# A change to a kernel

A Trainium2 kernel in raw Bass. Each change is traced through the code before it is run; then its result is given, and at the end why.

## The inputs

From the reference program:

~~~python
D_MODEL = 2048
BATCH = 1
SEQ = 256
DEPTH = 2
CHUNK = 64
N_MIXERS = 2
Q_BLOCK = 128
MLA_HEADS = 16
QK_NOPE = 128
QK_ROPE = 64
V_HEAD = 128
Q_LORA = 512
KV_LORA = 512
ROPE_THETA = 10000.0
MLA_QK = QK_NOPE + QK_ROPE
MLA_WIDTH = MLA_HEADS * V_HEAD
MLA_IN = Q_LORA + KV_LORA + QK_ROPE + MLA_WIDTH
ML_HEADS = 8
ML_QK = 128
ML_V = 256
ML_QK_WIDTH = ML_HEADS * ML_QK
ML_WIDTH = ML_HEADS * ML_V
CONV_W = 4
ML_IN = 2 * ML_QK_WIDTH + 2 * ML_WIDTH + 2 * ML_HEADS + ML_WIDTH
ALPHA = (2 * DEPTH) ** 0.25
BETA = (8 * DEPTH) ** -0.25
EPS = 1e-6
DEPTH_2 = 1
HEAD_DIM = 128
N_HEADS_A = D_MODEL // 256
N_KV_A = max(1, N_HEADS_A // 4)
N_HEADS_B = D_MODEL // 256
GRID_W = 64
NA_ROWS = 8
NA_COLS = 16
ROPE_AXIS_DIM = HEAD_DIM // 2
D_FF = -(-(8 * D_MODEL) // (3 * 256)) * 256
NORM_EPS = 1e-6
D_IN = sum(IN_SPLITS)
_drawn_inputs = setup_inputs
def setup_inputs(seed=0):
    out = dict(first_inputs(seed))
    for name, value in second_inputs(seed + 1).items():
        if name != "x":
            out[name + "_2"] = value
    return out
def setup_inputs(seed=0):
    import zlib
    import numpy as np
    out = dict(_drawn_inputs(seed))
    spreads = {}
    factors = {'mla_q_norm': 8.0,
     'mla_kv_norm': 8.0,
     'ml_conv_b': 8.0,
     'ml_head_norm': 8.0,
     'b_ada_2': 3.21,
     'norm1_w_2': 8.0,
     'q_norm_w_2': 8.0,
     'k_norm_w_2': 8.0,
     'nat_rpb_2': 8.0,
     'norm2_w_2': 3.644}
    for name, (base, spread) in spreads.items():
        noise = np.random.default_rng([zlib.crc32(name.encode()), seed]).standard_normal(out[name].shape)
        drawn = base * np.exp(spread * noise) if base else spread * noise
        out[name] = __import__('jax').numpy.asarray(drawn.astype(out[name].dtype))
    for name, factor in factors.items():
        out[name] = (out[name] * factor).astype(out[name].dtype)
    return out
~~~

## The kernel

This version passes the check below. Parts that the changes do not touch are left out, as marked.

~~~python
from contextlib import ExitStack
import concourse.bass as bass
from concourse import mybir
import numpy as np
ALU = mybir.AluOpType
ACT = mybir.ActivationFunctionType
AX_X = mybir.AxisListType.X
F32 = mybir.dt.float32
F32R = mybir.dt.float32r
I32 = mybir.dt.int32
P = 128
SEQ = 256
TOK = SEQ // P
D = 2048
KD = D // P
COLS = 1024
HALF = 512
# ... lines 18 to 39 left out
for _name, _n in (("ident", 128), ("inv_freq", 32), ("causal", 256), ("window", 64), ("zeros", PAD_ROWS * N_A * REL_R // 32),
# ... lines 41 to 63 left out
TURN_PLAN = (
    "c:dve kr@0:act krt@0:act krT@0:act z1@1:act cT@0:split8 qr@1:act qn0@0:act qn1@1:act qrT@0:dve kn0@1:dve "
    "kn1@0:act v0@1:act v1@0:act z0@1:act mo0@1:dve mo1@0:dve "
    "ada1a@1:act x1Ta@1:split5 mlq@0:taps8 x1Tb:split4 mlk@1:taps8 mv0:act gates:dve mv1@1:act mo_0:act mo_1:act mz0:act mz1@0:act "
    "yTa:split8 lo0:dve yTb:split8 lo1@1:dve "
    "ada1@0:dve hTa@1:split5 qa:act hTb:split4 kva@1:act qb:act kb:act g1@1:act qaT@1:act kaT@1:act vb@0:act "
    "ga0@1:act ga1@1:act gb0@1:act gb1:act oa0:dve ob0:dve oa1:dve ob1:dve mTa:split4 wo0:dve mTb:split4 wo1@1:dve "
    "ada2@0:dve h2Ta:split5 ffn0:product1 h2Tb@1:split4 ffn1@1:product1").split() \
# ... lines 72 to 88 left out
LAST_BLOCK = {"c": B_Z, "z1": B_QR, "qr": B_QN, "qn0": B_QN + 4, "qn1": B_KN, "kn0": B_KN + 4, "kn1": B_V,
              "v0": B_V + 4, "v1": B_Z0, "z0": B_MO, "mo0": B_MO + 16, "mo1": B_CONV, "mlq": B_CONV + 16,
              "mlk": B_VOZ, "lo0": B_LO + 16, "lo1": B_QA, "qa": B_KVA, "kva": B_QB, "qb": B_KB, "kb": B_VB,
# ... lines 92 to 99 left out
BANKS_BEFORE = {_name: 4 * _n for _n, _name in enumerate(
    ("cT", "x1Ta", "x1Tb", "yTa", "yTb", "hTa", "hTb", "mTa", "mTb", "h2Ta", "h2Tb"))}
# ... lines 102 to 105 left out
ADA_BESIDE = {"z1": 16, "kv": 12, "z0": 16, "mo0": 16, "mo1": 14, "mlq": 0, "mlk": 4, "mv0": 16, "mv1": 16, "mo_0": 16,
              "mo_1": 16, "mz0": 6, "mz1": 6, "lo0": 16, "lo1": 14,
# ... lines 108 to 136 left out
def two_block_kernel(nc, positions, x, xT, pack, const, gate_b, qk_norm, rpbT, mla_w_in, mla_w_qb, mla_w_kvb,
# ... lines 138 to 141 left out
    with ExitStack() as ctx:
        def at(name, kb, shape, dt=F32):
            return nc.alloc_sbuf_tensor_at(name, shape, dt, offset=BASE + int(kb * K))
# ... lines 145 to 151 left out
        X = at("X", 80, [P, TOK, D])
        ada_raw = at("ada_raw", 96, [P, RING, HALF])
        acc_g = at("acc_g", 104, [P, D])
        acc_s = at("acc_s", 112, [P, 2, D])
# ... lines 156 to 161 left out
        row_w = at("row_w", 128, [P, D])
        row_b = at("row_b", 136, [P, D])
        c_tok = at("c_tok", 144, [P, TOK, 2 * LORA])
        z_tok = at("z_tok", 152, [P, TOK, D])
# ... lines 166 to 183 left out
        oz = at("oz", 176.5, [P, TOK, D])
# ... lines 185 to 187 left out
        h_norm = at("h_norm", 160, [P, TOK, D])
        qa_tok = at("qa_tok", 128, [P, TOK, N_A, HD])
        yaL = at("yaL", 128, [P, N_A, SEQ], F32R)
        g_row = at("g_row", 136, [P, D])
# ... lines 192 to 209 left out
        g2_row = at("g2_row", 96, [P, D])
        final_row = at("final_row", 56, [P, D])
        tmp = at("tmp", 200, [P, COLS])
        ident = at("ident", 204, [P, P])
# ... lines 214 to 219 left out
        mvar = at("mvar", 206.4375, [P, TOK, 2])
        ss = at("ss", 206.46875, [P, 32])
        ra = at("ra", 206.59375, [P, 32])
        ry = at("ry", 206.71875, [P, 32])
# ... lines 224 to 247 left out
        causal = at("causal", 134, [P, SEQ])
        G_col = at("G_col", 135, [P, TOK, ML_H])
        E_col = at("E_col", 135.0625, [P, TOK, ML_H])
        dens = at("dens", 135.125, [P, 16])
        dinv = at("dinv", 135.1875, [P, 16])
        cos2 = at("cos2", 144, [P, TOK, HD // 2])
        sin2 = at("sin2", 144.5, [P, TOK, HD // 2])
        qkn = at("qkn", 145, [P, 2, HD])
# ... lines 256 to 261 stand in the diff
        block_done = sem("block_done")
        tiles_turned = sem("tiles_turned")
        turn_done = sem("turn_done")
        tile_split = sem("tile_split")
        taps_done = sem("taps_done")
        product_done = sem("product_done")
        freed_sem = {"act": sem("act_freed"), "dve": sem("dve_freed"), "split": tile_split, "taps": taps_done,
                     "product": product_done}
# ... lines 270 to 275 left out
        def ev(name):
            if name not in events:
                events[name] = sem("e_" + name)
            return events[name]
# ... lines 280 to 292 left out
        M2 = {n: sem(f"ml_{n}") for n in ("prep", "prepc", "st", "bc", "arg", "exp", "w", "pv", "h", "sq", "y",
                                          "hi")}
        def col(name, k):
            o = PACK[name][0] + k
            return pk[:, o:o + 1]
        def complete(name):
            if name in BANKS_BEFORE:
                return tiles_turned, BANKS_BEFORE[name] + 4
# ... lines 301 to 306 stand in the diff
        def landed(n, j):
            two = max(0, min(n + 1, B_DOWN) - B_FFN)
            two = (two + RING - 1 - j) // RING if two > 0 else 0
            return 16 * (n // RING + 1 + two)
        def acc_part(u):
            vec, part = u // 4, (u % 4) * HALF
            if vec in (2, 5):
# ... lines 314 to 320 stand in the diff
        x_starts = (0, 2, 4, 8, 12, KD)
        X_PARTS = len(x_starts) - 1
        def x_part(q):
            return slice(x_starts[q], x_starts[q + 1])
        def gate_up(g):
            return ps[:, g:g + 4 * HALF].rearrange("p (t c n) -> p t c n", t=TOK, c=2)
        block = ctx.enter_context(nc.Block())
        @block.sync
        def _(sp):
# ... lines 330 to 391 left out
            def input_beside(b):
                if b == 1:
                    sp.wait_ge(A1["summed"], MLA_H)
                if 1 <= b < 5:
                    tok, h = divmod(b - 1, 2)
                    load("x", X[:, tok, h * COLS:(h + 1) * COLS], x[0, tok * P:(tok + 1) * P, h * COLS:(h + 1) * COLS])
            blocks(B_MO + 16, 16, mla_w_out[0], COLS, input_beside)
            def first_rows(b):
                if b == 4:
                    sp.wait_ge(block_done, B_CONV)
                if 4 <= b < 8:
                    half_row("rows0", (row_w, row_b)[(b - 4) // 2], (ln_w, ln_b)[(b - 4) // 2], 0, b % 2)
# ... lines 404 to 411 left out
            def second_constants(b):
                if b == 14:
                    sp.wait_ge(tile_split, SPLIT_BASE["yTb"] + 8)
                if b in (14, 17):
                    half_row("rows1", row_w, ln_w, 1, (b - 14) // 3)
                if b in (20, 23):
                    half_row("rows1", row_b, ln_b, 1, (b - 20) // 3)
# ... lines 419 to 455 left out
            for q in range(2):
                sp.wait_ge(ev(f"result{2 * q}"), 1)
                sp.dma_start(out[0, 0:P, q * COLS:(q + 1) * COLS], X[:, 0, q * COLS:(q + 1) * COLS]) \
                  .then_inc(ev("stored"), 16)
            for c in range(2):
                for q in range(2):
                    cols_ = slice(q * COLS + c * HALF, q * COLS + (c + 1) * HALF)
                    sp.wait_ge(ev(f"result{q}"), 2 + c - q)
                    sp.dma_start(out[0, P:2 * P, cols_], X[:, 1, cols_]).then_inc(ev("stored"), 16)
            sp.wait_ge(ev("stored"), 96)
        @block.gpsimd
        def _(pool):
# ... lines 468 to 497 left out
            load("ident", ident[:, :], cst("ident"))
            load("pos", pos_i[:, :], positions)
            load("inv_freq", inv_freq[:, :], cst("inv_freq"))
            init_acc(0, acc_s[:, :, :].rearrange(flat), 0, 2 * D, 8)
# ... lines 502 to 513 left out
            init_acc(1, acc_g[:, :], 2 * D, D, 12)
# ... lines 515 to 527 left out
            pool.wait_ge(*complete("ada1"))
            pool.wait_ge(tile_split, SPLIT_BASE["hTa"] + 5)
            init_acc(2, acc_s[:, :, :].rearrange(flat), 3 * D, 2 * D, 20)
# ... lines 531 to 542 left out
            pool.wait_ge(ev("x_squares"), 9)
# ... lines 544 to 546 left out
        def _(act):
            own = [0]
            def link(ins):
                own[0] += 1
                ins.then_inc(s_act, 1)
                act.wait_ge(s_act, own[0])
            def hi_block(n, j, count):
# ... lines 554 to 556 left out
                nc.scalar.copy(hi[:, j, :], raw[:, j, :]).then_inc(hi_ready, 1)
# ... lines 558 to 596 left out
            def operand_part(names, part, event, gain, shift):
                name = names[part]
                g = grp(name)
# ... lines 600 to 610 left out
            def half_squares(q, event, scratch, toks=range(TOK)):
                for tok in toks:
                    act.wait_ge(ev(event), 2 * q + tok + 1)
                    nc.scalar.activation(scratch(tok, q), X[:, tok, q * COLS:(q + 1) * COLS], ACT.Square,
                                         accum_out=ss[:, 2 * q + tok:2 * q + tok + 1]).then_inc(ev("x_squares"), 1)
            def rms_tile(n, squares):
                act.wait_ge(ev("x_squares"), squares)
                act.wait_ge(ev("rms"), n)
                for q in range(2):
                    c = slice(q * COLS, (q + 1) * COLS)
                    nc.scalar.mul(h_norm[:, 0, c], X[:, 0, c], ry[:, 0:1]).then_inc(ev("h_norm0"), 1)
            def x_hi(q):
                act.wait_ge(ev(f"xT{q}"), 16)
                nc.scalar.copy(XH[:, x_part(q), :], xT_raw[:, x_part(q), :]).then_inc(ev("x_hi"), 1)
            x_hi(0)
            act.wait_ge(ev("w0_half"), 16)
            nc.scalar.copy(hi[:, 0, 0:HALF], raw[:, 0, 0:HALF]).then_inc(ev("hi0_half"), 1)
            act.wait_ge(w_landed[0], 16)
            nc.scalar.copy(hi[:, 0, HALF:COLS], raw[:, 0, HALF:COLS]).then_inc(hi_ready, 1)
# ... lines 630 to 633 left out
            def inputs_before(b):
                if b % RING == 0:
                    x_hi(b // RING + 1)
                if b == 15:
                    act.wait_ge(ev("small1"), 16)
                    nc.scalar.copy(small_parts[:, :, 0, :], small_raw[:, :, :]).then_inc(ev("small_hi"), 1)
# ... lines 640 to 647 left out
            for i in range(4):
                if i >= 2:
                    act.wait_ge(ev("c_squares"), i - 1)
                nc.scalar.activation(tmp[:, (i % 2) * HALF:(i % 2 + 1) * HALF], ps[:, g + i * HALF:g + (i + 1) * HALF],
                                     ACT.Square, accum_out=ss[:, i:i + 1]).then_inc(ev("c_squares"), 1)
            def key_rope_before(b):
                if b == 9:
                    act.wait_ge(*complete("kr"))
                    nc.scalar.copy(krf[:, :], ps[:, grp("kr"):grp("kr") + SEQ]).then_inc(freed_sem["act"], 1)
# ... lines 657 to 660 left out
            for r in range(2):
                rows_ = slice(r * ROPE, (r + 1) * ROPE)
                ins = nc.scalar.copy(krT[rows_, r, :], ps[rows_, g:g + SEQ])
# ... lines 664 to 666 left out
            g = grp("cT")
# ... lines 668 to 688 left out
            def mla_exp(h):
# ... lines 690 to 692 left out
                for blk, (o, nk) in enumerate(MLA_UNITS):
                    u = 2 * h + blk
                    ins = nc.scalar.activation(prob[:, h % 2, o:o + nk], ps[:, mla_score + o:mla_score + o + nk],
                                               ACT.Exp, bias=nmax[:, u:u + 1], accum_out=rsum[:, u:u + 1])
                ins.then_inc(A1["exped"], 1)
            def mla_copy(h):
# ... lines 699 to 701 left out
                nc.scalar.copy(probT[:, :], ps[:, mla_turned:mla_turned + 3 * P]).then_inc(A1["copied"], 1)
            def mla_hi(h):
                act.wait_ge(A1["backed"], h + 1)
                nc.scalar.copy(YH[:, mla_head(h), :], ps[:, mla_back:mla_back + SEQ]).then_inc(A1["hi"], 1)
# ... lines 706 to 708 left out
            for k in range(24):
# ... lines 710 to 713 left out
                if k == 7:
                    act.wait_ge(ev("z0_half"), 1)
                    nc.scalar.copy(z_tok[:, 0, 0:COLS], T("z0", 0)).then_inc(ev("z0_freed0"), 1)
                if k == 8:
                    act.wait_ge(*complete("z0"))
                    nc.scalar.copy(z_tok[:, 1, 0:COLS], T("z0", 1)).then_inc(freed_sem["act"], 1)
# ... lines 720 to 732 left out
            def norm_first(half):
                xs = X[:, 0, half * COLS:(half + 1) * COLS]
                nc.scalar.activation(xs, xs, ACT.Identity, scale=ry[:, 0:1], bias=shift_col[:, 0:1]) \
# ... lines 736 to 738 left out
            turn("ada1a")
            nc.scalar.copy(mods[:, 0, :], columns("ada1a", 0)).then_inc(freed_sem["act"], 1)
# ... lines 741 to 746 left out
            def conv_before(q):
                g = grp(("mlq", "mlk")[q])
# ... lines 749 to 762 left out
            nc.scalar.copy(small_parts[:, :, 0, :], small_raw[:, :, :]).then_inc(ev("small_hi"), 1)
# ... lines 764 to 785 left out
            def heads_before(b):
# ... lines 787 to 790 left out
                if b >= 9 and (b - 9) % 4 == 0:
                    h = (b - 9) // 4
                    for tok in range(TOK):
# ... lines 794 to 797 left out
                        nc.scalar.activation(tmp[:, (u % 4) * ML_V:(u % 4 + 1) * ML_V], h_tok[:, h, tok, :], ACT.Square,
                                             accum_out=ss[:, u:u + 1]).then_inc(M2["sq"], 1)
# ... lines 800 to 804 left out
            for name, k0, b0, b1 in (("yTa", 0, 3, 8), ("yTb", 8, 8, 16)):
                for k in range(0 if k0 else 2, 8):
                    if k % 2 == 0:
                        bank_turned(name, k // 2)
                    o = grp(name) + k * SEQ
                    nc.scalar.mul(XH[:, k0 + k, :], ps[:, o:o + SEQ], col("head_norm", k0 + k)).then_inc(M2["hi"], 1)
                    if k0 == 0 and k == 3:
                        heads_before(37)
                rest_blocks(B_LO, b0, b1)
# ... lines 814 to 828 stand in the diff
            act.wait_ge(freed_sem["dve"], FREED["ada1"][1])
            modulated = (lambda k: A_col[:, k:k + 1], lambda k: mods[:, 0, k:k + 1])
            operand_part(("hTa", "hTb"), 0, "h_full", *modulated)
            rest_blocks(B_QA, 4, 8)
            operand_part(("hTa", "hTb"), 1, "h_full", *modulated)
            rest_blocks(B_QA, 8, 16)
            first4(B_KVA)
            each_tok("qa", lambda t: qa_tok[:, t].rearrange(flat))
# ... lines 837 to 856 left out
            def blk_step(i):
                if i < 32:
# ... lines 859 to 862 left out
                    nc.scalar.activation(prob2[:, i % 3, :], ps[:, o:o + SEQ], ACT.Exp, bias=nmax2[:, i:i + 1],
                                         accum_out=rsum2[:, i:i + 1]).then_inc(A3["exped"], 1)
                if i >= 3 and i % 2 and i < 34:
# ... lines 866 to 869 left out
                    nc.scalar.copy(probT2[:, :, :].rearrange(flat), ps[:, turn_slot:turn_slot + HALF]) \
                      .then_inc(A3["copied"], 1)
                if i >= 4 and i % 2 == 0:
# ... lines 873 to 875 left out
                    nc.scalar.copy(H[:, hh, :], ps[:, value_slot:value_slot + SEQ]).then_inc(A3["hi"], 1)
# ... lines 877 to 903 left out
            for name in ("mTa", "mTb"):
                g = grp(name)
                for k in range(4):
                    k0 = (8 if name == "mTb" else 0) + 2 * k
                    bank_turned(name, k)
                    nc.scalar.copy(XH[:, k0:k0 + 2, :].rearrange(flat), ps[:, g + k * HALF:g + (k + 1) * HALF]) \
# ... lines 910 to 916 left out
            half_squares(0, "x3", lambda t, q: h_norm[:, t, q * COLS:(q + 1) * COLS])
            rest(B_WO + 16, 16)
            scratch = lambda t, q: h_norm[:, t, q * COLS:(q + 1) * COLS]
# ... lines 920 to 926 left out
            act.wait_ge(freed_sem["dve"], FREED["ada2"][1])
# ... lines 928 to 932 left out
            def ffn_hi(p):
                act.wait_ge(ev("ffn_turned"), p + 1)
                g = grp(f"ffn{p}")
                nc.scalar.copy(FH[:, 4 * p:4 * p + 4, :].rearrange(flat), ps[:, g:g + COLS]) \
# ... lines 937 to 957 left out
            for tok in range(TOK):
                if tok == 0:
                    half_squares(1, "x4", lambda t, q: xsq[:, 2 * t + q, :], (tok,))
                else:
                    for c in range(2):
                        act.wait_ge(ev("x4"), 4 + c)
                        nc.scalar.activation(xsq[:, 3, c * HALF:(c + 1) * HALF],
                                             X[:, 1, COLS + c * HALF:COLS + (c + 1) * HALF], ACT.Square,
                                             accum_out=ss[:, 3 * (c + 1):3 * (c + 1) + 1]).then_inc(ev("x_squares"), 1)
                    act.wait_ge(ev("last_weighted"), 1)
                    nc.scalar.mul(X[:, 0, COLS:], X[:, 0, COLS:], ry[:, 0:1]).then_inc(ev("result2"), 1)
                act.wait_ge(ev("rms"), 5 + tok)
                for c in range(tok + 1):
                    cols_ = slice(c * HALF, (c + 1) * HALF) if tok else slice(0, COLS)
                    nc.scalar.mul(X[:, tok, cols_], X[:, tok, cols_], ry[:, tok:tok + 1]).then_inc(ev("result0"), 1)
        @block.vector
        def _(dve):
# ... lines 975 to 981 left out
            def link(ins):
                after(mark(ins))
            def lo_block(n, j):
                dve.wait_ge(hi_ready, n + 1)
                nc.vector.tensor_tensor(lo[:, j, :], raw[:, j, :], hi[:, j, :].bitcast(F32), ALU.subtract) \
# ... lines 987 to 1022 left out
            def turn(name):
                dve.wait_ge(*complete(name))
                return grp(name)
# ... lines 1026 to 1028 left out
            def rsqrt(n, scale, src, event=None, at=0):
                a, y, t = ra[:, at:at + n], ry[:, at:at + n], rt[:, at:at + n]
                if n == 1:
# ... lines 1032 to 1036 left out
                    link(nc.vector.scalar_tensor_tensor(out=y, in0=t, scalar=3.0, in1=y, op0=ALU.subtract,
                                                        op1=ALU.mult))
                    link(nc.vector.scalar_tensor_tensor(out=t, in0=y, scalar=a, in1=y, op0=ALU.mult, op1=ALU.mult))
                    link(nc.vector.scalar_tensor_tensor(out=t, in0=t, scalar=40.0 / 3.0, in1=t, op0=ALU.subtract,
# ... lines 1041 to 1070 left out
            def residual(name, q, between=skip):
                turn(name)
                for tok in range(TOK):
                    xs = X[:, tok, q * COLS:(q + 1) * COLS]
# ... lines 1075 to 1085 left out
            def last_residual(name, tok):
# ... lines 1087 to 1090 left out
                xs = X[:, tok, COLS:]
# ... lines 1092 to 1103 left out
            def split_operand(part, event, n0, first_lo=False):
                for k, n in ((0, 1), (1, 1), (2, 2), (4, 2), (6, 2)) if part == 0 else ((k, 2) for k in range(8, 16, 2)):
# ... lines 1106 to 1111 left out
                    nc.vector.tensor_tensor(l, src, h.bitcast(F32), ALU.subtract).then_inc(tile_split, 1)
# ... lines 1113 to 1115 left out
            def x_lo(q):
                dve.wait_ge(ev("x_hi"), q + 1)
                nc.vector.tensor_tensor(XL[:, x_part(q), :], xT_raw[:, x_part(q), :],
                                        XH[:, x_part(q), :].bitcast(F32), ALU.subtract).then_inc(ev("x_lo"), 1)
            x_lo(0)
            dve.wait_ge(ev("hi0_half"), 1)
            nc.vector.tensor_tensor(lo[:, 0, 0:HALF], raw[:, 0, 0:HALF], hi[:, 0, 0:HALF].bitcast(F32),
                                    ALU.subtract).then_inc(ev("lo0_half"), 1)
            dve.wait_ge(hi_ready, 1)
            nc.vector.tensor_tensor(lo[:, 0, HALF:COLS], raw[:, 0, HALF:COLS], hi[:, 0, HALF:COLS].bitcast(F32),
                                    ALU.subtract).then_inc(lo_ready, 1)
# ... lines 1127 to 1164 left out
            def key_lo():
                dve.wait_ge(ev("small_hi"), 1)
                nc.vector.tensor_tensor(small_parts[:, :, 1, :], small_raw[:, :, :],
                                        small_parts[:, :, 0, :].bitcast(F32), ALU.subtract).then_inc(ev("small_lo"), 1)
            def fold_table():
                dve.wait_ge(ev("ident"), 16)
# ... lines 1171 to 1267 left out
            def mla_lo(h):
                dve.wait_ge(A1["hi"], h + 1)
                hd = mla_head(h)
                nc.vector.tensor_tensor(YL[:, hd, :], ps[:, mla_back:mla_back + SEQ], YH[:, hd, :].bitcast(F32),
                                        ALU.subtract).then_inc(A1["lo"], 1)
# ... lines 1273 to 1308 left out
            def quarter(name, tok, c, event):
                dve.wait_ge(*event)
                for cc in c:
                    xs = X[:, tok, COLS + cc * HALF:COLS + (cc + 1) * HALF]
                    o = grp(name) + (2 * tok + cc) * HALF
                    ins = nc.vector.scalar_tensor_tensor(out=xs, in0=xs, scalar=ALPHA, in1=ps[:, o:o + HALF],
# ... lines 1315 to 1320 left out
                    mark(nc.vector.bn_stats(st[:, tok, 2 + cc, :], xs))
            quarter("mo1", 0, (0, 1), (ev("mo1_half"), 1))
            quarter("mo1", 1, (0,), (ev("mo1_three"), 1))
            def statistics(tok):
                after(own[0])
                link(nc.vector.bn_aggr(mvar[:, tok, :], st[:, tok, :, :]))
                rsqrt(1, 1.0, mvar[:, tok, 1:2], at=tok)
            statistics(0)
            nc.vector.scalar_tensor_tensor(out=shift_col[:, 0:1], in0=mvar[:, 0, 0:1], scalar=-1.0, in1=ry[:, 0:1],
# ... lines 1330 to 1332 left out
            for half in range(2):
                xs = X[:, 1, half * COLS:(half + 1) * COLS]
                nc.vector.tensor_scalar(xs, xs, mvar[:, 1, 0:1], ry[:, 1:2], ALU.subtract, ALU.mult) \
                  .then_inc(ev("normed1"), 1)
            split_operand(0, "x1_full", B_CONV, first_lo=True)
            def x1_rows(i):
                def do():
# ... lines 1340 to 1348 left out
                    nc.vector.tensor_tensor(X[:, tok, :], X[:, tok, :], (row_b if i % 2 else row_w)[:, :],
# ... lines 1350 to 1355 left out
            def conv_before(q):
                g = grp(("mlq", "mlk")[q])
# ... lines 1358 to 1374 left out
            nc.vector.tensor_tensor(small_parts[:, :, 1, 0:40], small_raw[:, :, 0:40],
                                    small_parts[:, :, 0, 0:40].bitcast(F32), ALU.subtract).then_inc(ev("small_lo"), 1)
# ... lines 1377 to 1393 left out
            link(nc.vector.scalar_tensor_tensor(out=gf[:, :], in0=gf[:, :], scalar=0.0, in1=ge[:, :], op0=ALU.min,
                                                op1=ALU.subtract))
            link(nc.vector.tensor_tensor_scan(gF[:, :], gM[:, :], gf[:, :], 0.0, ALU.mult, ALU.add))
            link(nc.vector.tensor_tensor(gi[:, :], gi[:, :], gF[:, :], ALU.subtract))
# ... lines 1398 to 1451 left out
            def norm_factors(u0):
# ... lines 1453 to 1455 left out
                rsqrt(8, 1.0 / ML_V, ss[:, u0:u0 + 8])
            def gated(u0, n):
                dve.wait_ge(ev("z_used"), 1 + u0 // 8)
                for u in range(u0, u0 + n):
                    h, tok = u // 2, u % 2
                    o = oz[:, tok, h * ML_V:(h + 1) * ML_V]
                    nc.vector.scalar_tensor_tensor(out=o, in0=h_tok[:, h, tok, :], scalar=ry[:, u % 8:u % 8 + 1], in1=o,
# ... lines 1463 to 1481 left out
            def split_y(name, k0, ks):
                for k in ks:
                    o = grp(name) + k * SEQ
# ... lines 1485 to 1488 left out
                    nc.vector.scalar_tensor_tensor(out=XL[:, k0 + k, :], in0=ps[:, o:o + SEQ],
                                                   scalar=col("head_norm", k0 + k),
                                                   in1=XH[:, k0 + k, :].bitcast(F32), op0=ALU.mult, op1=ALU.subtract) \
# ... lines 1492 to 1507 left out
            residual("lo0", 0, lambda: rest_blocks(B_LO + 16, 4, 5, 16, "lo1"))
# ... lines 1509 to 1515 left out
            rest_blocks(B_LO + 16, 5, 16, 16, "lo1")
            def rms_token(tok, n_squares, src):
                dve.wait_ge(ev("x_squares"), n_squares)
                if src is None:
                    src = ss[:, 4 + tok:5 + tok]
                    link(nc.vector.tensor_tensor(src, ss[:, tok:tok + 1], ss[:, 2 + tok:3 + tok], ALU.add))
                rsqrt(1, 1.0 / D, src, ev("rms"), at=tok)
            def normalise_second(halves):
                for half in halves:
# ... lines 1525 to 1546 stand in the diff
            split_operand(0, "h_full", B_QA)
            rest_blocks(B_QA, 4, 8, 16)
            split_operand(1, "h_full", B_QA)
            rest_blocks(B_QA, 8, 16, 16, beside=("qa", 4))
            first4(B_KVA)
            rest(B_KVA, 8, "kva")
            first4(B_QB)
            def norm_heads(x, heads, which):
                sq = tmp[:, 0:heads * HD].rearrange("p (h e) -> p h e", e=HD)
                def squares():
                    link(nc.vector.tensor_tensor(sq, x, x, ALU.mult))
                    link(nc.vector.tensor_reduce(ss[:, 0:heads], sq, AX_X, ALU.add))
                def scale():
                    rsqrt(heads, 1.0 / HD, ss[:, 0:heads])
                    link(nc.vector.tensor_tensor(x, x, ry[:, 0:heads].unsqueeze(2).broadcast_to([P, heads, HD]),
# ... lines 1562 to 1567 left out
            def rope_heads(x, heads, tok, event):
# ... lines 1569 to 1581 left out
                def sums():
                    mark(nc.vector.tensor_tensor(x0, t[0], t[1], ALU.subtract))
# ... lines 1584 to 1620 left out
            def blk_maximum(i):
                if i >= 5 and i % 2:
# ... lines 1623 to 1625 left out
                    nc.vector.tensor_tensor(L[:, hh, :], ps[:, value_slot:value_slot + SEQ],
                                            H[:, hh, :].bitcast(F32), ALU.subtract).then_inc(A3["lo"], 1)
# ... lines 1628 to 1661 left out
            def split_merged(name, k):
                g = grp(name)
                k0 = (8 if name == "mTb" else 0) + 2 * k
                dve.wait_ge(ev("m_hi"), k0 // 2 + 1)
                nc.vector.tensor_tensor(XL[:, k0:k0 + 2, :].rearrange(flat), ps[:, g + k * HALF:g + (k + 1) * HALF],
                                        XH[:, k0:k0 + 2, :].rearrange(flat).bitcast(F32), ALU.subtract) \
# ... lines 1668 to 1700 left out
            def gated_token(name, q, tok, row, event):
                xs = X[:, tok, q * COLS:(q + 1) * COLS]
# ... lines 1703 to 1708 left out
                nc.vector.tensor_tensor(xs, xs, tmp[:, :], ALU.add).then_inc(ev(event), 1)
# ... lines 1710 to 1721 left out
            rms_token(0, 5, None)
# ... lines 1723 to 1725 left out
            rms_token(1, 6, None)
            normalise_second((0,))
            modulation("ada2", "norm2", True)
            normalise_second((1,))
            split_operand(0, "h2_full", B_FFN)
            def ffn_product(p):
                up = gate_up(grp(f"ffn{p}"))[:, :, 1, :]
# ... lines 1733 to 1735 left out
            def ffn_lo(p):
                g = grp(f"ffn{p}")
                dve.wait_ge(ev("ffn_hi"), p + 1)
                nc.vector.tensor_tensor(FL[:, 4 * p:4 * p + 4, :].rearrange(flat), ps[:, g:g + COLS],
                                        FH[:, 4 * p:4 * p + 4, :].rearrange(flat).bitcast(F32),
                                        ALU.subtract).then_inc(product_done, 1)
# ... lines 1742 to 1759 left out
            dve.wait_ge(ev("x_squares"), 8)
# ... lines 1761 to 1768 left out
            def last_quarter(c):
                dve.wait_ge(*(complete("down1") if c else (ev("down1_three"), 1)))
                cols_ = slice(COLS + c * HALF, COLS + (c + 1) * HALF)
# ... lines 1772 to 1774 left out
                nc.vector.tensor_tensor(X[:, 1, cols_], X[:, 1, cols_], t, ALU.add).then_inc(ev("x4"), 1)
            last_quarter(0)
            last_quarter(1)
            dve.wait_ge(ev("x_squares"), 10)
            link(nc.vector.tensor_tensor(ss[:, 3:4], ss[:, 3:4], ss[:, 1:2], ALU.add))
            dve.wait_ge(ev("x_squares"), 11)
            link(nc.vector.tensor_tensor(ss[:, 6:7], ss[:, 6:7], ss[:, 3:4], ALU.add))
            rms_token(1, 11, ss[:, 6:7])
            for c in range(2):
                cols_ = slice(COLS + c * HALF, COLS + (c + 1) * HALF)
# ... lines 1785 to 1788 left out
        def _(pe):
            mm = nc.tensor.matmul
            def start(name):
                if LAST_IN_GROUP[name] is not None:
                    kind, n = FREED[LAST_IN_GROUP[name]]
                    pe.wait_ge(freed_sem[kind], n)
                return grp(name)
# ... lines 1796 to 1906 left out
            def unread(o, n):
                for _i in range(n):
                    mm(ps[:, o:o + P], ones[:, :], ones[:, :], start=True, stop=True, skip_group_check=True)
            def first_block(g, b):
                for c in range(2):
                    for w, xs in ((hi, (XH, XL)), (lo, (XH,))):
# ... lines 1913 to 1916 left out
                        for x in xs:
                            pe.wait_ge(ev("x_hi" if x is XH else "x_lo"), 1)
                            for tok in range(TOK):
                                o = g + (2 * tok + c) * HALF
                                ins = mm(ps[:, o:o + HALF], x[:, b, tok * P:(tok + 1) * P],
                                         w[:, b, c * HALF:(c + 1) * HALF], start=(b == 0 and w is hi and x is XH),
                                         stop=False, skip_group_check=True)
                ins.then_inc(block_done, 1)
            pe.wait_ge(ev("ones"), 1)
            unread(grp("z1"), 9)
# ... lines 1927 to 1930 left out
            def key_rope_after(b):
                if b == 4:
                    small_linear("kr", ROPE, 1)
                if b == 7:
# ... lines 1935 to 1937 left out
                    for tok in range(TOK):
                        ins = mm(ps[:, g + 2 * tok * HALF:g + 2 * tok * HALF + ROPE], krf[:, tok * P:(tok + 1) * P],
                                 fold[:, :], start=True, stop=True, skip_group_check=True)
# ... lines 1941 to 1957 left out
            def mla_scores(h):
# ... lines 1959 to 1964 left out
                for blk, (o, nk) in enumerate(MLA_UNITS):
                    t = slice(blk * P, (blk + 1) * P)
                    dst = ps[:, mla_score + o:mla_score + o + nk]
                    mm(dst, qT[:, hd, t], kT[:, hd, 0:nk], start=(blk == 0), stop=False, skip_group_check=True)
                    ins = mm(dst, qrT[:, hd // 2, t], krT[:, hd % 2, 0:nk], start=False, stop=True,
                             skip_group_check=True)
                ins.then_inc(A1["scored"], 1)
            def mla_turns(h):
# ... lines 1973 to 1975 left out
                for n in range(3):
                    ins = nc.tensor.transpose(ps[:, mla_turned + n * P:mla_turned + (n + 1) * P],
                                              prob[:, h % 2, n * P:(n + 1) * P], ident[:, :])
                ins.then_inc(A1["turned"], 1)
            def mla_values(h):
# ... lines 1981 to 1984 left out
                for n, (tok, keys) in enumerate(((0, 0), (1, 0), (1, 1))):
                    o = mla_value + tok * P
                    ins = mm(ps[:, o:o + P], probT[:, n * P:(n + 1) * P], v_tok[:, keys, hd * P:(hd + 1) * P],
                             start=(n == 0), stop=(tok == keys), skip_group_check=True)
                ins.then_inc(A1["summed"], 1)
            def mla_backs(h):
# ... lines 1991 to 1993 left out
                for tok in range(TOK):
                    ins = nc.tensor.transpose(ps[:, mla_back + tok * P:mla_back + (tok + 1) * P],
                                              y_tok[:, (2 * h + tok) % 4, :], ident[:, :])
# ... lines 1997 to 2008 left out
            def z_part(b, tok):
                if tok == 0:
                    pe.wait_ge(lo_ready, B_Z0 + b + 1)
                ins = token_part(grp("z0"), 16, XH, XL, b, tok)
# ... lines 2013 to 2016 left out
            def out_part(b, tok):
# ... lines 2018 to 2024 left out
                ins = token_part(grp("mo0"), 16, YH, YL, b, tok, row=mla_head(b))
# ... lines 2026 to 2046 left out
            def ada_columns(name, vecs, units):
                g = start(name)
                pe.wait_ge(ada_used, 16 * units)
                for n, vec in enumerate(vecs):
                    for k in range(KD):
                        o = g + (KD * n + k) * COPIES[name]
                        ins = mm(ps[:, o:o + COPIES[name]], acc_s[:, vec, k * P:(k + 1) * P],
                                 ones[:, 0:COPIES[name]], start=True, stop=True, skip_group_check=True)
                done(ins)
            ada_columns("ada1a", (0,), 4)
            start("x1Ta")
            x1_ready = [(ev("normed0"), 1), (ev("normed1"), 1)]
            turn_first("x1Ta", X, x1_ready, [(k, t) for k in range(8) for t in range(TOK)])
# ... lines 2060 to 2063 left out
            transposes("x1Tb", operand_tiles(X, 8))
# ... lines 2065 to 2069 left out
            def prepare_heads():
                pe.wait_ge(freed_sem["act"], FREED["mo_1"][1])
                pe.wait_ge(ev("exp_m"), 1)
                for n, src in enumerate((gi, gF)):
                    for tok in range(TOK):
                        o = 6 * HALF + 16 * n + 8 * tok
                        ins = nc.tensor.transpose(ps[:, o:o + 8], src[:, tok * P:(tok + 1) * P], ident[0:8, 0:8])
# ... lines 2077 to 2079 left out
            def head_scores(h):
# ... lines 2081 to 2083 left out
                mm(ps[:, b:b + SEQ], select[:, h, :], ge[:, :], start=True, stop=True,
                   skip_group_check=True).then_inc(M2["bc"], 1)
# ... lines 2086 to 2089 left out
                mm(ps[:, b:b + SEQ], kk[:, 0:P], qq, start=True, stop=True, skip_group_check=True)
                mm(ps[:, b + SEQ:b + SEQ + P], kk[:, P:SEQ], qq[:, P:SEQ], start=True, stop=True,
                   skip_group_check=True).then_inc(M2["st"], 1)
            def head_values(h):
                pe.wait_ge(M2["w"], h + 1)
                d = decay[:, h % 2, :]
                for tok in range(TOK):
# ... lines 2097 to 2102 left out
                    for n, (w, s) in enumerate(parts):
                        ins = mm(ps[:, b:b + ML_V + 1], w, mv[:, s, h, :], start=(n == 0),
                                 stop=(n == len(parts) - 1), skip_group_check=True)
# ... lines 2106 to 2125 left out
            token_major("lo0", B_LO, 16, XH, XL, y_tiles, blocks=(6, 16))
            token_major("lo1", B_LO + 16, 16, XH, XL, half_done=True)
            def ada_row(name, units):
                g = start(name)
                pe.wait_ge(ada_used, 16 * units)
                for n in range(4):
                    ins = mm(ps[:, g + n * HALF:g + (n + 1) * HALF], ones[:, :], acc_g[:, n * HALF:(n + 1) * HALF],
                             start=True, stop=True, skip_group_check=True)
# ... lines 2134 to 2141 stand in the diff
            token_major("qa", B_QA, 16, XH, XL, h_tiles, blocks=(0, 5))
            pe.wait_ge(ev("h_norm0"), 2)
            pe.wait_ge(ev("h_norm1_rest"), 1)
            transposes("hTb", operand_tiles(h_norm, 8))
            token_major("qa", B_QA, 16, XH, XL, h_tiles, blocks=(5, 16))
            token_major("kva", B_KVA, 8, XH, XL, per_block=2)
            feature_major("qb", B_QB, 16, XH, XL)
            feature_major("kb", B_KB, 16, XH, XL)
# ... lines 2150 to 2161 left out
            def blk_step(i):
                if i == 0:
                    pe.wait_ge(freed_sem["act"], FREED["vb"][1])
                if i < 32:
                    h, t = (i % 16) // 2, slice(i % 2 * P, (i % 2 + 1) * P)
# ... lines 2167 to 2170 left out
                    mm(ps[:, o:o + SEQ], q, k, start=True, stop=True, skip_group_check=True).then_inc(A3["scored"], 1)
                if i >= 4 and i % 2 == 0:
# ... lines 2173 to 2177 left out
                    for t in range(TOK):
                        v = vb_tok[:, t, h * HD:(h + 1) * HD] if h < N_A \
                            else kva_tok[:, t, N_KV + (h - N_A) // (N_A // N_KV), :]
                        ins = mm(ps[:, o:o + SEQ], v, probT2[:, t, :], start=(t == 0), stop=(t == TOK - 1),
                                 skip_group_check=True)
                    ins.then_inc(A3["summed"], 1)
                if 2 <= i < 34:
# ... lines 2185 to 2188 left out
                    for t in range(TOK):
                        o = turn_slot + t * SEQ + u % 2 * P
                        ins = nc.tensor.transpose(ps[:, o:o + P], prob2[:, u % 3, t * P:(t + 1) * P], ident[:, :])
                    ins.then_inc(A3["turned"], 1)
            def gate_slot(slot):
                q, r = divmod(slot, 16)
                name, n0 = ("ga0", "ga1", "gb0")[q], B_MERGE + 16 * q
                g = grp(name)
# ... lines 2197 to 2237 left out
            ada_columns("ada2", (0, 1), 20)
            start("h2Ta")
            turn_first("h2Ta", h_norm, h2_ready, [(k, t) for k in range(8) for t in range(TOK)])
            def turn_product(p):
                pe.wait_ge(ev("ffn_product"), p + 1)
                g = grp(f"ffn{p}")
                for f in range(4):
                    for tok in range(TOK):
                        o = g + f * SEQ + tok * P
                        ins = nc.tensor.transpose(ps[:, o:o + P], tmp[:, tok * HALF + f * P:tok * HALF + (f + 1) * P],
                                                  ident[:, :])
# ... lines 2249 to 2255 left out
            transposes("h2Tb", operand_tiles(h_norm, 8))
# ... lines 2257 to 2266 left out
def shape_constants():
# ... lines 2268 to 2271 left out
    put("ident", np.eye(P))
# ... lines 2273 to 2279 left out
    tok = np.arange(SEQ)
# ... lines 2281 to 2286 left out
_OUTS = [((1, SEQ, D), "float32")]
def kernel(**inputs):
# ... lines 2289 to 2297 left out
    args = {
# ... lines 2299 to 2307 left out
        "final_w": i["final_w_2"].reshape(1, D),
# ... lines 2309 to 2321 left out
~~~

## The check

Each version is built for the chip and then run in the instruction-level simulator with its race detector on. The run must end, and the outputs must be finite and agree with the reference within bounds. A version can fail by a data race, a semaphore race, a deadlock, NaN or inf, wrong values, a read of memory that it has not written, or a refusal by the build. The simulator fills memory that was never written with NaN and refuses most reads of bytes that still belong to an earlier tile. The race detector takes semaphore waits and drains, with what follows from them, as order. Queue order serves between TensorE's matmuls and transposes, except in the row-tile case below; on another engine it does not order a compute instruction's write after an earlier compute instruction's read, whatever the distance. It also counts as data races, when nothing orders them, two engines on one PSUM bank and 32-partition quadrant, reads included; two matmuls from different row tiles of one tiling mode into one bank and quadrant; and two Pool instructions in which different Q7 cores both read or both write the same 16 partitions, the cores being counted from each operand's start partition. A wait on an engine's compute instruction covers its earlier compute instructions. Most reads of SBUF or PSUM bytes last written under another tensor's name are refused, padding included.

## Change 1, to the kernel above

~~~diff
--- before.py
+++ after.py
@@ -256,6 +256,7 @@
         window = at("window", 195.25, [P, GRID_W])
         padded = nc.dram_tensor("padded_bias", [2, 2 * GRID_W - 1, N_A * REL_R], F32, kind="Internal").ap()
         rope2 = at("rope2", 146, [P, 2, HALF])
+        scale0 = at("scale0", 196, [P, P])
         ps = ctx.enter_context(nc.psum_tensor("ps", [P, 8 * HALF], F32))
         w_landed = [sem(f"w_landed{i}") for i in range(RING)]
         hi_ready, lo_ready = sem("hi_ready"), sem("lo_ready")
@@ -301,6 +302,8 @@
             return (block_done, LAST_BLOCK[name]) if name in LAST_BLOCK else (turn_done, TURN_COUNT[name])
         def grp(name):
             return GROUP[name] * 4 * HALF
+        def row0_at(q):
+            return 2 * HALF if q == 0 else grp("lo1")
         def T(name, tok, w=COLS):
             g = grp(name) + tok * 2 * HALF
             return ps[:, g:g + w]
@@ -314,7 +317,7 @@
                 return acc_g[:, part:part + HALF], 1 if vec == 2 else 3
             return acc_s[:, vec % 3, part:part + HALF], 0 if vec < 2 else 2
         flat = "p a b -> p (a b)"
-        COPIES = {"ada1a": P, "ada1": P, "ada2": P // 2}
+        COPIES = {"ada1a": P, "ada1": P // 2, "ada2": P // 2}
         def columns(name, n):
             o = grp(name) + KD * n * COPIES[name]
             return ps[:, o:o + KD * COPIES[name]].rearrange("p (k c) -> p k c", k=KD)[:, :, 0]
@@ -814,15 +817,20 @@
             first4(B_LO + 16)
             rest(B_LO + 16, 16)
             first4(B_QA)
-            act.wait_ge(ev("x2_rows"), 1)
-            nc.scalar.activation(h_norm[:, 0, :], X[:, 0, :], ACT.Square, accum_out=ss[:, 0:1]) \
-              .then_inc(ev("x_squares"), 1)
+            for q in range(2):
+                act.wait_ge(ev("row_made"), q + 1)
+                cols_ = slice(q * COLS, (q + 1) * COLS)
+                nc.scalar.activation(h_norm[:, 0, cols_], ps[:, row0_at(q):row0_at(q) + COLS], ACT.Square,
+                                     accum_out=ss[:, 2 * q:2 * q + 1]) \
+                  .then_inc(ev("x_squares" if q else "first_squares"), 1)
+                nc.scalar.copy(X[:, 0, cols_], ps[:, row0_at(q):row0_at(q) + COLS]).then_inc(ev("row_copied"), 1)
             for q in range(2):
                 cols_ = slice(q * COLS, (q + 1) * COLS)
-                act.wait_ge(ev("x2_rows"), 2 + q)
+                act.wait_ge(ev("x2_rows"), 1 + q)
                 nc.scalar.activation(h_norm[:, 1, cols_], X[:, 1, cols_], ACT.Square,
                                      accum_out=ss[:, 1 + 2 * q:2 + 2 * q]) \
                   .then_inc(ev("x_squares" if q else "first_squares"), 1)
+            act.wait_ge(ev("row_copied"), 2)
             rms_tile(1, 1)
             act.wait_ge(ev("rms"), 2)
             nc.scalar.mul(h_norm[:, 1, COLS:], X[:, 1, COLS:], ry[:, 1:2]).then_inc(ev("h_norm1_rest"), 1)
@@ -1525,22 +1533,30 @@
                     cols_ = slice(half * COLS, (half + 1) * COLS)
                     nc.vector.tensor_scalar(h_norm[:, 1, cols_], X[:, 1, cols_], ry[:, 1:2], None, ALU.mult) \
                       .then_inc(ev("h_norm1"), 1)
+            def x2_weighted(tok):
+                for q in range(2):
+                    xs = X[:, tok, q * COLS:(q + 1) * COLS]
+                    nc.vector.scalar_tensor_tensor(out=xs, in0=xs, scalar=mvar[:, tok, 0:1],
+                                                   in1=row_w[:, q * COLS:(q + 1) * COLS], op0=ALU.subtract,
+                                                   op1=ALU.mult).then_inc(ev(f"x2_weighted{tok}"), 1)
             def x2_rows(tok):
-                link(nc.vector.scalar_tensor_tensor(out=X[:, tok, :], in0=X[:, tok, :], scalar=mvar[:, tok, 0:1],
-                                                    in1=row_w[:, :], op0=ALU.subtract, op1=ALU.mult))
-                for q in range(tok + 1):
-                    cols_ = slice(q * COLS, (q + 1) * COLS) if tok else slice(0, D)
+                for q in range(2):
+                    cols_ = slice(q * COLS, (q + 1) * COLS)
+                    dve.wait_ge(ev(f"x2_weighted{tok}"), q + 1)
                     nc.vector.scalar_tensor_tensor(out=X[:, tok, cols_], in0=X[:, tok, cols_],
                                                    scalar=ry[:, tok:tok + 1], in1=row_b[:, cols_], op0=ALU.mult,
                                                    op1=ALU.add).then_inc(ev("x2_rows"), 1)
             last_residual("lo1", 0)
+            nc.vector.tensor_scalar(scale0[:, :], ident[:, :], ry[:, 0:1], None, ALU.mult).then_inc(ev("scale0"), 1)
             dve.wait_ge(ev("rows1"), 64)
-            x2_rows(0)
+            x2_weighted(0)
             last_residual("lo1", 1)
+            x2_weighted(1)
             x2_rows(1)
-            rms_token(0, 1, ss[:, 0:1])
+            dve.wait_ge(ev("first_squares"), 1)
+            rms_token(0, 1, None)
             modulation("ada1", "norm1", False)
-            dve.wait_ge(ev("first_squares"), 1)
+            dve.wait_ge(ev("first_squares"), 2)
             rms_token(1, 2, None)
             normalise_second((0,))
             lo_block(B_QA, 0)
@@ -2134,8 +2150,24 @@
                 done(ins)
             h_ready = [(ev("h_norm0"), 1), (ev("h_norm1"), 1)]
             first_token, second_token = ([(k, tok) for k in range(8)] for tok in range(TOK))
+            pe.wait_ge(ev("rows1"), 64)
+            pe.wait_ge(ev("scale0"), 1)
+            start("ada1")
+            for n in range(4):
+                o = row0_at(n // 2) + n % 2 * HALF
+                mm(ps[:, o:o + HALF], ident[:, :], row_b[:, n * HALF:(n + 1) * HALF], start=True, stop=False,
+                   skip_group_check=True)
+            for n in range(4):
+                o = row0_at(n // 2) + n % 2 * HALF
+                pe.wait_ge(ev("x2_weighted0"), n // 2 + 1)
+                ins = mm(ps[:, o:o + HALF], scale0[:, :], X[:, 0, n * HALF:(n + 1) * HALF], start=False, stop=True,
+                         skip_group_check=True)
+                if n % 2:
+                    ins.then_inc(ev("row_made"), 1)
             ada_columns("ada1", (1,), 8)
-            unread(start("hTa"), 28)
+            start("hTa")
+            pe.wait_ge(ev("row_copied"), 2)
+            unread(grp("hTa"), 8)
             turn_first("hTa", h_norm, h_ready, first_token)
             turn_first("hTa", h_norm, h_ready, second_token)
             h_tiles = chunks_ready("hTa")
~~~

### Trace

1. Hunks in order.
- Allocations: `scale0` at 196 KiB, [128,128] F32, 512 bytes per partition.
- Helper `row0_at(q)`: PSUM column 1024 for q=0, `grp("lo1")` for q=1.
- `COPIES["ada1"]` goes from 128 to 64.
- ScalarE: squares and copies of token 0 now come from PSUM. They use `row_made`, `row_copied`, `first_squares`, `x_squares`, `ss` columns 0 and 2, and `h_norm[:,0]`. The `x2_rows` waits become 1 and 2.
- VectorE: `x2_weighted(tok)` is split from `x2_rows`, `scale0` is made, `x2_rows(0)` is gone, `rms_token(0, 1, None)` is new, and `first_squares` is waited at 1 and 2.
- TensorE: eight F32 matmuls into four banks before `ada1`, then a `row_copied` wait and 8 `unread` instead of 28.

2. PSUM map. The plan gives `lo1@1`, `ada1@0`, `hTa@1`, and a group is 2048 columns. Group 0 is banks 0-3 and group 1 is banks 4-7. `row0_at(0)` = 1024 covers banks 2,3; `row0_at(1)` = 2048 covers banks 4,5. `ada1` has one vector: 16*64 = 1024 columns, banks 0,1. The old 128 copies would have filled banks 0-3 and run over the new row. `columns` uses the same constant, so its stride is 64 and the sixteen values are still found.

3. Can TensorE overwrite a bank still being read? Banks 2,3 follow `start("ada1")`, which waits for the last use of group 0 to be freed. Banks 4,5 held token 0 of `lo1`. Their reader is `last_residual("lo1", 0)`, and `scale0` is issued after it on VectorE. `pe.wait_ge(ev("scale0"), 1)` covers VectorE's earlier instructions, so those reads are over. VectorE may still read token 1 in banks 6,7, which are different banks.

4. Accumulation. n=0 writes bank 2, n=1 bank 3, n=2 bank 4, n=3 bank 5, each with `start=True`. The second loop returns to the same banks with `start=False`. No other `start=True` touches these banks in between, so the bits stay set, as the Trainium skill's PSUM page requires. Each instruction has 512 F32 columns, one bank. The sum is `row_b + ry*(X-mean)*row_w`, since `scale0` is ident times `ry[:,0:1]`, a diagonal and so its own transpose. That is the old result. All operands are F32, not F32R.

5. Operands before their reads. `row_b` is complete at `rows1` 64: four half rows of 16. `scale0` is written whole, under that name, before TensorE reads it. X half 0 is read after `x2_weighted0` 1 (n=0,1), half 1 after 2 (n=2,3). Does `scale0` read a stale `ry`? `statistics` reads `ry` directly after `rsqrt`, and `norm_heads` does too, so `rsqrt` ends with its own wait. The end of `last_residual` is left out; the old code read `mvar` straight after it.

6. Write after read on VectorE. `rms_token(0)` rewrites `ry[:,0:1]`, which `scale0` read. `scale0`'s signal reaches TensorE, then `row_made`, ScalarE and `x_squares`, on which VectorE waits. `x2_weighted(0)` reads `mvar[:,0]`, with no rewrite nearby. `x2_rows(1)` reads `X[:,1]` behind the `x2_weighted1` waits at 1 and 2, half by half. Its reads of `ry[:,1:2]` precede `x2_rows` 2, which ScalarE needs for the last square, and VectorE waits for that before `rms_token(1)`.

7. ScalarE q=0: `row_made` 1 comes after n=1, so banks 2,3 are complete and X columns 0-1023 have been read by TensorE. The copy may overwrite them. Meanwhile TensorE reads columns 1024-2047 and writes banks 4,5, both disjoint. q=1: `row_made` 2 comes after n=3, with the same result. TensorE's `ada1` goes to banks 0,1, away from ScalarE's banks 2,3 and 4,5, and VectorE's `ada1` reads are in banks 0,1 too.

8. Sums. Token 0 writes `ss` 0 and 2, token 1 writes 1 and 3. `rms_token(tok, ., None)` adds `ss[tok]` and `ss[2+tok]` into `ss[4+tok]`, giving 0+2 into 4 and 1+3 into 5. Counts: `first_squares` 1 then 2, `x_squares` 1 then 2, all from ScalarE in order. VectorE waits (1,1) for token 0 and (2,2) for token 1. The `x_squares` total is still 2, so the later 5 and 6 hold.

9. `h_norm[:,0]` is scratch for the squares, then rewritten in `rms_tile(1, 1)`. Its wait on `x_squares` 1 covers both token 0 squares. It also reads `X[:,0]`, written by the copies: `act.wait_ge(ev("row_copied"), 2)` stands before it. `ry` comes through `rms` 1.

10. Reuse of the banks. `hTa` takes banks 4-7: `start("hTa")` waits for `lo1`, then `row_copied` 2 covers ScalarE's copies and squares. This same wait precedes any later use of banks 2,3. The 8 `unread` write one 128-column piece of the group and hold nothing needed.

11. Could the engines wait in a circle? TensorE needs `scale0` and `x2_weighted0`, which need only `lo1` token 0 and `rows1`. The `rows1` loads are issued beside blocks up to b=23 of the 32 `lo` blocks, before the end of `lo1`. ScalarE then needs `row_made`. VectorE needs `lo1` token 1, all issued earlier, then the squares, then `ada1`. TensorE needs `row_copied`, which needs no `hTa`. No cycle.

12. `x2_rows` now ends at 2, not 3; the printed waits are 1 and 2. X token 0 is next touched by VectorE in the `wo0` gating, far behind TensorE work that depends on ScalarE. The later overlays of 128-144 KiB (`qa_tok`, `g_row`) are written after TensorE results that follow the `row_b` reads.

13. Placement of `scale0`, 196 to 196.5 KiB: `window` ends at 195.5, `oz` at 192.5, and `tmp` starts at 200. Other tensors around 196 are left out, so a clash is neither shown nor excluded.

14. Weighing. The riskiest new access is TensorE's write into banks 4,5 while `lo1` is being drained; the `scale0` wait closes it, and `row_copied` 2 closes the reuse by `hTa`. No fault follows from the printed lines. What remains is an unseen tenant at 196 KiB or an unseen waiter on `x2_rows`. The forecast is that the version passes.

Verdict before the run: it passes the check (chance of passing: 83 in 100).

### Result

The version passed the check. It also gave the right result on a Trainium2 chip.

## Why change 1 passed

A near version failed with a data race:

~~~text
RaceCondition: Single-core race (core 0)
READ(X_54) without proper synchronization with prior op WRITE(X_54) which is Activation instruction #484, but this READ is only synchronized with Activation instructions through #483.
Prior Instruction I-4127 : ACT TensorCopy out=[dt.float32@X_54_set+1024:[[4096, 128], [1, 1024]]] in=[dt.float32@ps_set+2048:[[4096, 128], [1, 1024]]]  update:S[e_row_copied]++1
Current Instruction I-4135 : ACT Activation out=[dt.float32@h_norm_90_set+1024:[[4096, 128], [1, 1024]]] in=[dt.float32@X_54_set+1024:[[4096, 128], [1, 1024]], 0, dt.float32@ry_126_set:[[32, 128], [1, 1]], 0] func=ActivationFunctionType.Identity  update:S[e_h_norm0]++1
~~~

From that version to this one:

~~~diff
--- before.py
+++ after.py
@@ -831,4 +831,5 @@
                                      accum_out=ss[:, 1 + 2 * q:2 + 2 * q]) \
                   .then_inc(ev("x_squares" if q else "first_squares"), 1)
+            act.wait_ge(ev("row_copied"), 2)
             rms_tile(1, 1)
             act.wait_ge(ev("rms"), 2)
~~~

The easiest place to break is ScalarE reading back its own output. Each trip of the new loop issues a square that increments `first_squares` or `x_squares`, and then `nc.scalar.copy(X[:, 0, cols_], ...)`. `rms_tile(1, 1)` soon reads `X[:, 0, c]`.

Its own waits do not cover the last copy. `x_squares` reaches 1 at the q=1 square, which precedes the q=1 copy, and `rms` 1 descends from that square through VectorE. By the check's rule, a wait on an engine's compute instruction covers its earlier compute instructions. The q=0 copy is therefore ordered and the q=1 copy is not.

The near version's message says exactly this. The read I-4135 starts at `X_54_set+1024`. It is synchronized with Activation instructions only through #483, while the write, I-4127, is #484 and updates `e_row_copied`.

`act.wait_ge(ev("row_copied"), 2)` waits on the second copy itself, so both halves of X are covered before `rms_tile`. TensorE's own `row_copied` wait orders TensorE and does nothing for this ScalarE read.

The reused PSUM banks hold too. The row uses banks 2 to 5 and `ada1`, at 64 copies, only 0 and 1. The `scale0` wait puts VectorE's token 0 reads of `lo1` before TensorE writes banks 4 and 5, and `row_copied` 2 guards `hTa`.

The trace in hindsight. The forecast was right. Step 9 decided it: it names the copies into `X[:,0]` and the line `act.wait_ge(ev("row_copied"), 2)` before their read. It did not work out that `x_squares` 1 stops one instruction short of the second copy.

Step 5 is false in "`statistics` reads `ry` directly after `rsqrt`": the printed `statistics` ends with its `rsqrt` call, and the `shift_col` instruction after `statistics(0)` reads `ry`.

Left-out lines carried the end of `rsqrt` and of `last_residual` in step 5, the caller of `second_constants` in step 11, and the tenants near 196 KiB in step 13. The pass settles these for the simulator's check; the right result on a chip is a separate run.

To carry over. When a copy is added after an instruction whose semaphore already orders later readers on the same engine, check whether that semaphore covers the copy too. Here the square's increment came one instruction too early for the read of X.
